# PSUM slot tags of the b/a gate projection and buffer depth in the delta-rule scan

A Trainium2 kernel in Tile, reviewed for correctness before it was run.

## The reference

~~~python
import jax
import jax.numpy as jnp
from jax import lax
import numpy as np
D_MODEL = 2048
BATCH = 1
SEQ = 512
DEPTH = 1
DEC_BATCH = 1
DEC_SEQ = 256
PAST_LEN = 128
MIX_WIDTH = D_MODEL
ATTN_HEAD_DIM = 128
ATTN_WIDTH = MIX_WIDTH // 2
ATTN_HEADS = ATTN_WIDTH // ATTN_HEAD_DIM
DILATED_PATTERNS = ((128, 1), (512, 4), (2048, 16))
ATTN_BLOCK = 64
DN_KEY_DIM = 128
DN_VAL_DIM = 128
DN_VAL_WIDTH = MIX_WIDTH - ATTN_WIDTH
DN_HEADS = DN_VAL_WIDTH // DN_VAL_DIM
DN_KEY_WIDTH = DN_HEADS * DN_KEY_DIM
DN_CONV_CH = 2 * DN_KEY_WIDTH + DN_VAL_WIDTH
CONV_WIDTH = 5
CHUNK = 64
N_DIR = 2
PROJ_SIZES = (ATTN_WIDTH, ATTN_WIDTH, ATTN_WIDTH, ATTN_WIDTH,
              DN_KEY_WIDTH, DN_KEY_WIDTH, DN_VAL_WIDTH, DN_VAL_WIDTH,
              N_DIR * DN_HEADS, N_DIR * DN_HEADS)
PROJ_WIDTH = sum(PROJ_SIZES)
NORM_EPS = 1e-6
NEG_BIG = -1e30
kernel_name = 'hybrid_dilated_attn_gated_deltanet_encoder'
def rms_norm(x, gain):
    xf = x.astype(jnp.float32)
    y = xf * lax.rsqrt(jnp.mean(xf * xf, axis=-1, keepdims=True) + NORM_EPS)
    return (y * gain.astype(jnp.float32)).astype(x.dtype)
def l2_norm(x):
    return x * lax.rsqrt(jnp.sum(x * x, axis=-1, keepdims=True) + NORM_EPS)
def alibi_slopes(n_heads):
    return jnp.asarray([2.0 ** (-8.0 * (h + 1) / n_heads) for h in range(n_heads)], jnp.float32)
def dilated_window_branch(q, k, v, slopes, window, dilation):
    B, S, H, Dh = q.shape
    half = window // (2 * dilation)
    blk = ATTN_BLOCK
    L = S // dilation
    nblk = -(-L // blk)
    Lp = nblk * blk
    def to_blocks(t):
        t = t.reshape(B, L, dilation, H, Dh).transpose(0, 2, 1, 3, 4)
        t = jnp.pad(t, ((0, 0), (0, 0), (0, Lp - L), (0, 0), (0, 0)))
        return t.reshape(B, dilation, nblk, blk, H, Dh)
    def neighbours(t):
        tp = jnp.pad(t, ((0, 0), (0, 0), (1, 1), (0, 0), (0, 0), (0, 0)))
        return jnp.concatenate([tp[:, :, :-2], tp[:, :, 1:-1], tp[:, :, 2:]], axis=3)
    qb = to_blocks(q)
    kw = neighbours(to_blocks(k))
    vw = neighbours(to_blocks(v))
    qi = jnp.arange(nblk)[:, None] * blk + jnp.arange(blk)[None, :]
    ki = jnp.arange(nblk)[:, None] * blk - blk + jnp.arange(3 * blk)[None, :]
    off = jnp.abs(ki[:, None, :] - qi[:, :, None])
    valid = (off <= half) & ((ki >= 0) & (ki < L))[:, None, :]
    bias = -slopes[None, :, None, None] * (off * dilation).astype(jnp.float32)[:, None]
    valid = valid[:, None]
    s = jnp.einsum('brnqhe,brnkhe->brnhqk', qb, kw) * (Dh ** -0.5) + bias
    s = jnp.where(valid, s, NEG_BIG)
    m = jnp.max(s, axis=-1)
    p = jnp.where(valid, jnp.exp(s - m[..., None]), 0.0)
    l = jnp.sum(p, axis=-1)
    num = jnp.einsum('brnhqk,brnkhe->brnqhe', p, vw)
    def from_blocks(t):
        t = t.reshape((B, dilation, Lp) + t.shape[4:])[:, :, :L]
        t = jnp.moveaxis(t, 1, 2)
        return t.reshape((B, S) + t.shape[3:])
    return (from_blocks(jnp.swapaxes(m, -1, -2)),
            from_blocks(jnp.swapaxes(l, -1, -2)),
            from_blocks(num))
def dilated_attention(q, k, v):
    slopes = alibi_slopes(q.shape[2])
    outs = [dilated_window_branch(q, k, v, slopes, w, d) for (w, d) in DILATED_PATTERNS]
    m_all = jnp.stack([o[0] for o in outs], axis=0)
    l_all = jnp.stack([o[1] for o in outs], axis=0)
    n_all = jnp.stack([o[2] for o in outs], axis=0)
    scale = jnp.exp(m_all - jnp.max(m_all, axis=0, keepdims=True))
    den = jnp.sum(l_all * scale, axis=0)
    return jnp.sum(n_all * scale[..., None], axis=0) / den[..., None]
def short_conv(x, w):
    K, C = w.shape
    return lax.conv_general_dilated(x, w[:, None, :], window_strides=(1,),
                                    padding=[(K // 2, K // 2)],
                                    dimension_numbers=('NWC', 'WIO', 'NWC'),
                                    feature_group_count=C)
def chunk_gated_delta_rule(q, k, v, g, beta):
    B, S, H, Dk = q.shape
    Dv = v.shape[-1]
    n = S // CHUNK
    def chunks(t):
        return jnp.moveaxis(t.reshape((B, n, CHUNK, H) + t.shape[3:]), 3, 1)
    q, k, v, g, beta = chunks(q), chunks(k), chunks(v), chunks(g), chunks(beta)
    q = q * (Dk ** -0.5)
    gc = jnp.cumsum(g, axis=-1)
    incl = jnp.tril(jnp.ones((CHUNK, CHUNK), bool))
    strict = jnp.tril(jnp.ones((CHUNK, CHUNK), bool), -1)
    diff = gc[..., :, None] - gc[..., None, :]
    decay = jnp.where(incl, jnp.exp(jnp.where(incl, diff, 0.0)), 0.0)
    k_beta = k * beta[..., None]
    a = jnp.where(strict, jnp.einsum('bhnid,bhnjd->bhnij', k_beta, k) * decay, 0.0)
    t_mat = a + jnp.eye(CHUNK, dtype=a.dtype)
    u = lax.linalg.triangular_solve(t_mat, v * beta[..., None], left_side=True, lower=True, unit_diagonal=True)
    w = lax.linalg.triangular_solve(t_mat, k_beta * jnp.exp(gc)[..., None], left_side=True, lower=True, unit_diagonal=True)
    intra = jnp.einsum('bhnid,bhnjd->bhnij', q, k) * decay
    def step(state, xs):
        qc, kc, uc, wc, gcc, ic = xs
        v_new = uc - jnp.einsum('bhck,bhkv->bhcv', wc, state)
        o = (jnp.einsum('bhck,bhkv->bhcv', qc * jnp.exp(gcc)[..., None], state)
             + jnp.einsum('bhij,bhjv->bhiv', ic, v_new))
        g_last = gcc[..., -1]
        state = (state * jnp.exp(g_last)[..., None, None]
                 + jnp.einsum('bhck,bhcv->bhkv', kc * jnp.exp(g_last[..., None] - gcc)[..., None], v_new))
        return state, o
    xs = tuple(jnp.moveaxis(t, 2, 0) for t in (q, k, u, w, gc, intra))
    state0 = jnp.zeros((B, H, Dk, Dv), jnp.float32)
    _, o = lax.scan(step, state0, xs)
    o = jnp.moveaxis(o, 0, 2)
    return jnp.moveaxis(o, 1, 3).reshape(B, S, H, Dv)
def mixer_layer(x, norm_g, w_in, conv_w, a_log, dt_bias, dn_gain, w_out):
    B, S, _ = x.shape
    f32 = jnp.float32
    h = rms_norm(x, norm_g)
    proj = jnp.einsum('bsd,dp->bsp', h, w_in.astype(h.dtype)).astype(f32)
    split_at = [int(i) for i in np.cumsum(PROJ_SIZES)[:-1]]
    aq, ak, av, ag, dq, dk, dv, dg, b_raw, a_raw = jnp.split(proj, split_at, axis=-1)
    attn = dilated_attention(aq.reshape(B, S, ATTN_HEADS, ATTN_HEAD_DIM),
                             ak.reshape(B, S, ATTN_HEADS, ATTN_HEAD_DIM),
                             av.reshape(B, S, ATTN_HEADS, ATTN_HEAD_DIM))
    attn = attn.reshape(B, S, ATTN_WIDTH) * jax.nn.silu(ag)
    qkv = jax.nn.silu(short_conv(jnp.concatenate([dq, dk, dv], axis=-1), conv_w.astype(f32)))
    dq, dk, dv = jnp.split(qkv, [DN_KEY_WIDTH, 2 * DN_KEY_WIDTH], axis=-1)
    dq = l2_norm(dq.reshape(B, S, DN_HEADS, DN_KEY_DIM))
    dk = l2_norm(dk.reshape(B, S, DN_HEADS, DN_KEY_DIM))
    dv = dv.reshape(B, S, DN_HEADS, DN_VAL_DIM)
    beta = jax.nn.sigmoid(b_raw).reshape(B, S, N_DIR, DN_HEADS)
    g = -jnp.exp(a_log.astype(f32)) * jax.nn.softplus(a_raw.reshape(B, S, N_DIR, DN_HEADS) + dt_bias.astype(f32))
    o_fwd = chunk_gated_delta_rule(dq, dk, dv, g[:, :, 0], beta[:, :, 0])
    flip = lambda t: jnp.flip(t, axis=1)
    o_bwd = flip(chunk_gated_delta_rule(flip(dq), flip(dk), flip(dv), flip(g[:, :, 1]), flip(beta[:, :, 1])))
    dn = rms_norm(o_fwd + o_bwd, dn_gain).reshape(B, S, DN_VAL_WIDTH) * jax.nn.silu(dg)
    mixed = jnp.concatenate([attn, dn], axis=-1).astype(x.dtype)
    return x + jnp.einsum('bsm,md->bsd', mixed, w_out.astype(x.dtype))
def encoder(x, norm_in_gain, w_in, conv_w, a_log, dt_bias, delta_norm_gain, w_out, final_norm_gain):
    for l in range(DEPTH):
        x = mixer_layer(x, norm_in_gain[l], w_in[l], conv_w[l], a_log[l], dt_bias[l],
                        delta_norm_gain[l], w_out[l])
    return rms_norm(x, final_norm_gain)
def setup_inputs(seed: int = 0) -> dict:
    key = jax.random.key(seed)
    ks = jax.random.split(key, 11)
    f32 = jnp.float32
    x_prompt = jax.random.normal(ks[0], (BATCH, SEQ, D_MODEL), f32)
    x_sample = jax.random.normal(ks[1], (DEC_BATCH, DEC_SEQ, D_MODEL), f32)
    norm_in_gain = 1.0 + 0.02 * jax.random.normal(ks[2], (DEPTH, D_MODEL), f32)
    w_in = jax.random.normal(ks[3], (DEPTH, D_MODEL, PROJ_WIDTH), f32) * (D_MODEL ** -0.5)
    conv_w = jax.random.normal(ks[4], (DEPTH, CONV_WIDTH, DN_CONV_CH), f32) * (CONV_WIDTH ** -0.5)
    a_log = jnp.log(jax.random.uniform(ks[5], (DEPTH, N_DIR, DN_HEADS), f32, minval=1.0, maxval=16.0))
    dt = jnp.exp(jax.random.uniform(ks[6], (DEPTH, N_DIR, DN_HEADS), f32,
                                    minval=float(np.log(1e-3)), maxval=float(np.log(1e-1))))
    dt_bias = dt + jnp.log(-jnp.expm1(-dt))
    delta_norm_gain = 1.0 + 0.02 * jax.random.normal(ks[7], (DEPTH, DN_VAL_DIM), f32)
    w_out = jax.random.normal(ks[8], (DEPTH, MIX_WIDTH, D_MODEL), f32) * (MIX_WIDTH ** -0.5)
    final_norm_gain = 1.0 + 0.02 * jax.random.normal(ks[9], (D_MODEL,), f32)
    return {'x_prompt': x_prompt, 'x_sample': x_sample, 'norm_in_gain': norm_in_gain, 'w_in': w_in,
            'conv_w': conv_w, 'a_log': a_log, 'dt_bias': dt_bias, 'delta_norm_gain': delta_norm_gain,
            'w_out': w_out, 'final_norm_gain': final_norm_gain}
def reference(x_prompt, x_sample, norm_in_gain, w_in, conv_w, a_log, dt_bias, delta_norm_gain, w_out, final_norm_gain):
    y_prompt = encoder(x_prompt, norm_in_gain, w_in, conv_w, a_log, dt_bias, delta_norm_gain, w_out, final_norm_gain)
    y_sample = encoder(x_sample, norm_in_gain, w_in, conv_w, a_log, dt_bias, delta_norm_gain, w_out, final_norm_gain)
    return (y_prompt, y_sample)
_drawn_inputs = setup_inputs
def setup_inputs(seed=0):
    import zlib
    import numpy as np
    out = dict(_drawn_inputs(seed))
    spreads = {}
    factors = {'norm_in_gain': 4.217, 'delta_norm_gain': 6.963, 'final_norm_gain': 2.786}
    for name, (base, spread) in spreads.items():
        noise = np.random.default_rng([zlib.crc32(name.encode()), seed]).standard_normal(out[name].shape)
        drawn = base * np.exp(spread * noise) if base else spread * noise
        out[name] = jnp.asarray(drawn.astype(out[name].dtype))
    for name, factor in factors.items():
        out[name] = (out[name] * factor).astype(out[name].dtype)
    return out
~~~

## The kernel before

This version deadlocked:

~~~text
DeadlockException: Deadlock detected!
Tile tab0_9993 (needed by I-9994, InstDMACopy from kernel.py::566) is waiting for a slot of tag 'DN' of pool 'sp' (bufs=1); all of that tag's slots are held by DN_557.
Tile rms0_475 (needed by I-476, InstMatmult from kernel.py::97) is waiting for a slot of tag 'sa' of pool 'pd' (bufs=2); all of that tag's slots are held by ab0_83, ab1_84.
Tile mmf48_0_726 (needed by I-738, InstMatmult from kernel.py::83) is waiting for a slot of tag 'mm' of pool 'pm' (bufs=4); all of that tag's slots are held by mmf32_0_577, mmf32_1_578, mmk0_0_81, mmk0_1_82.
Tile hif48_20_798 (needed by I-799, InstTensorCopy from kernel.py::72) is waiting for a slot of tag 'whi' of pool 'wp' (bufs=4); all of that tag's slots are held by hif48_00_730, hif48_01_734, hif48_10_764, hif48_11_768.
Tile stf41_0_878 (needed by I-879, InstDMACopy from kernel.py::67) is waiting for a slot of tag 'wst' of pool 'wp' (bufs=2); all of that tag's slots are held by stf48_2_796, stf48_3_830.
If the tiles on a line above must be live at the same time, raise bufs= for their tag or give some of them another tag.
  line 737, in kernel: with tile.TileContext(nc) as tc:
~~~

Parts that the change does not touch are left out, as marked.

~~~python
import numpy as np
import concourse.bass as bass
import concourse.tile as tile
from concourse import mybir
F32 = mybir.dt.float32
F32R = mybir.dt.float32r
AF = mybir.ActivationFunctionType
ALU = mybir.AluOpType
AX = mybir.AxisListType
PSUM = bass.MemoryType.PSUM
WPRI = 1500
WBUF = (2, 4)
SUB = lambda nc: nc.vector
P = 128
D = 2048
NK = 16
T = 768
TP, TS = 512, 256
NT = T // P
HALF = T // 2
NH = 8
EPS = 1e-6
DK_SCALE = 128.0 ** -0.5
C_ID, C_GT, C_LT, C_LE, C_GE, C_ONE, C_NF, C_NB = [i * P for i in range(8)]
def constants():
    m = np.arange(P)[:, None]
    i = np.arange(P)[None, :]
    f = np.float32
    neg = f(-1e30)
    return np.concatenate([
        (m == i), (m > i), (m < i), (m <= i), (m >= i), np.ones((P, P)),
        np.where(i < m, neg, 0), np.where(i > m, neg, 0),
    ], axis=1).astype(f)
def bias_tables():
    delta = np.arange(896)[None, :] - 384 - np.arange(P)[:, None]
    a = np.abs(delta)
    cnt = sum(((a % d == 0) & (a <= 64 * d)).astype(np.int64) for d in (1, 4, 16))
    lncnt = np.where(cnt > 0, np.log(np.maximum(cnt, 1)), -1e30)
    return np.stack([lncnt - 2.0 ** -(h + 1) * a for h in range(NH)]).astype(np.float32)
MARK=[]
def MK(label,i):
    MARK.append((label,getattr(i,"name",None) or i.ins.name))
    return i
def encoder_kernel(tc, xT, wt, wab, wo, convw, gain, dngain, fgain, alog, dtb, cst, tabs, yT, dbg=None):
    nc = tc.nc
    V, A, G, PE, SY = nc.vector, nc.scalar, nc.gpsimd, nc.tensor, nc.sync
    dbg = dbg or {}
    mixD = tc.dram_tile([NK, P, T], F32, name="mixD")
    with (
        tc.tile_pool(name="cp", bufs=1) as cp,
        tc.tile_pool(name="xp", bufs=1) as xp,
        tc.tile_pool(name="wp", bufs=1) as wp,
        tc.tile_pool(name="pm", bufs=4, space=PSUM) as pm,
        tc.tile_pool(name="pd", bufs=4, space=PSUM) as pd,
    ):
        def side_ps(name, tag="sa"):
            return pd.tile([P, 512], F32, tag=tag, name=name, bufs=2)
        def const(c, n, name, dt=F32):
            t = cp.tile([P, n], F32, name=name)
            SY.dma_start(t, cst[:, c:c + n])
            return t
        g_in = cp.tile([P, NK], F32, name="g_in")
        SY.dma_start(g_in, gain)
        def wsplit(src, name):
            with tc.high_priority(offset=WPRI):
                ws = wp.tile([P, 512], F32, tag="wst", name="st" + name, bufs=WBUF[0])
                SY.dma_start(ws, src)
                r = []
                for j in (0, 1):
                    c = slice(256 * j, 256 * j + 256)
                    hi = wp.tile([P, 256], F32R, tag="whi", name=f"hi{name}{j}", bufs=WBUF[1])
                    A.copy(hi, ws[:, c])
                    lo = wp.tile([P, 256], F32R, tag="wlo", name=f"lo{name}{j}", bufs=WBUF[1])
                    V.tensor_tensor(out=lo, in0=ws[:, c], in1=hi.bitcast(F32), op=ALU.subtract)
                    r.append((hi, lo))
            return r
        xh, xl = [None] * NK, [None] * NK
        def xtiles(k, what):
            xh[k] = xp.tile([P, T], F32R, tag=f"xh{k}", name=f"xh_{what}{k}")
            xl[k] = xp.tile([P, T], F32R, tag=f"xl{k}", name=f"xl_{what}{k}")
        def kstep(ps, hi, lo, c0, m, k, first, last):
            for h in (0, 1):
                PE.matmul(ps[h][:m, :HALF], hi[:, c0:c0 + m], xh[k][:, h * HALF:(h + 1) * HALF], start=first, stop=False)
            for h in (0, 1):
                PE.matmul(ps[h][:m, :HALF], hi[:, c0:c0 + m], xl[k][:, h * HALF:(h + 1) * HALF], start=False, stop=False)
            for h in (0, 1):
                PE.matmul(ps[h][:m, :HALF], lo[:, c0:c0 + m], xh[k][:, h * HALF:(h + 1) * HALF], start=False, stop=last)
        def acc_pair(name):
            return [pm.tile([P, 512], F32, tag="mm", name=f"mm{name}_{h}") for h in (0, 1)]
        rB = cp.tile([P, T], F32, name="rB")
        eps_t = cp.tile([P, 1], F32, name="eps_t")
        V.memset(eps_t, EPS)
        def rms_rows(acc, out, ones):
            for h in (0, 1):
                s = slice(h * HALF, (h + 1) * HALF)
                pr = side_ps(f"rms{h}")
                PE.matmul(pr[:, :HALF], ones, acc[:, s], start=True, stop=True)
                A.activation(out[:, s], pr[:, :HALF], AF.Ln, bias=eps_t, scale=1.0 / D)
            A.activation(out, out, AF.Exp, scale=-0.5)
        with tc.tile_pool(name="sp", bufs=1) as sp:
            KB = 256
            TAGS = dict(f768=(3 * KB, 2), kq=(6 * KB, 2), AT=(6 * KB, 1), intra=(6 * KB, 2), XT=(6 * KB, 1), DN=(896, 1),
                        PB=(4 * KB, 1), PBT=(4 * KB, 1), dec=(2 * KB, 1), ktok=(3 * KB, 2), vtok=(3 * KB, 2),
                        oacc=(3 * KB, 1), cacc=(T + 4, 1), tmp=(256, 1), T3=(384, 1))
            def st(tag, shape, name, dt=F32):
                n, bufs = TAGS[tag]
                t = sp.tile([P, n], dt, tag=tag, name=name, bufs=bufs)
                w = int(np.prod(shape))
                v = t[:, :w]
                if len(shape) == 2:
                    v = v.rearrange("p (a b) -> p a b", a=shape[0])
                elif len(shape) == 3:
                    v = v.rearrange("p (a b c) -> p a b c", a=shape[0], b=shape[1])
                return v
            def f768(name):
                return st("f768", (T,), name)
            ps_k0 = acc_pair("k0")
            ps_ab = [side_ps("ab0"), side_ps("ab1")]
            xacc = f768("xacc")
            spots = ("AT", "intra", "XT", "kq", "kq", "oacc", "ktok", "vtok")
            hab = None
            for k in range(NK):
                xst = st(spots[k % 8], (T,), f"xst{k}")
                SY.dma_start(xst, xT[k])
                if k == 0:
                    wst = st("dec", (512,), "wab")
                    SY.dma_start(wst, wab)
                    hab = [st("PB", (512,), "habh", F32R), st("PBT", (512,), "habl", F32R)]
                    A.copy(hab[0], wst)
                    V.tensor_tensor(out=hab[1], in0=wst, in1=hab[0].bitcast(F32), op=ALU.subtract)
                if k % 4 == 0:
                    hk = wsplit(wt[40][:, k * P:(k + 4) * P], f"k0_{k}")
                xtiles(k, "x")
                A.mul(xh[k], xst, g_in[:, k:k + 1])
                V.scalar_tensor_tensor(out=xl[k], in0=xst, scalar=g_in[:, k:k + 1], in1=xh[k].bitcast(F32),
                                       op0=ALU.mult, op1=ALU.subtract)
                if k == 0:
                    A.activation(xacc, xst, AF.Square)
                else:
                    A.activation(xst, xst, AF.Square)
                    G.tensor_tensor(out=xacc, in0=xacc, in1=xst, op=ALU.add)
                kstep(ps_k0, *hk[k % 4 // 2], (k % 2) * P, P, k, k == 0, k == NK - 1)
                kstep(ps_ab, *hab, k * 32, 32, k, k == 0, k == NK - 1)
            ident = const(C_ID, P, "ident")
            mgl = st("oacc", (2, P), "mgl")
            SY.dma_start(mgl, cst[:, C_GT:C_GT + 2 * P].rearrange("p (a b) -> p a b", a=2))
            m_gt, m_lt = mgl[:, 0], mgl[:, 1]
            m_le = const(C_LE, P, "m_le")
            m_ge = const(C_GE, P, "m_ge")
            ones = const(C_ONE, P, "ones")
            cw = cp.tile([P, 24, 5], F32, name="cw")
            SY.dma_start(cw, convw)
            dng = cp.tile([P, 1], F32, name="dng")
            SY.dma_start(dng, dngain)
            L_r, id_r = [], None
            for nm, m in (("gt", m_gt), ("lt", m_lt)):
                t = cp.tile([P, P], F32R, name="r_" + nm)
                A.copy(t, m)
                L_r.append(t)
            id_r = cp.tile([P, P], F32R, name="id_r")
            A.copy(id_r, ident)
            negm = cp.tile([P, 2, P], F32R, name="negm")
            ngst = f768("ngst")
            SY.dma_start(ngst[:, :2 * P], cst[:, C_NF:C_NF + 2 * P])
            A.copy(negm, ngst[:, :2 * P].rearrange("p (d i) -> p d i", d=2))
            m_in = (m_le, m_ge)
            rms_rows(xacc, rB, ones)
            SH = [P, 2, NT, NH]
            def gt(name, dt=F32, shape=SH):
                return cp.tile(shape, dt, name=name)
            scr = st("AT", (6, 2 * NT * NH), "scr")
            def gtmp(j):
                return scr[:, j].rearrange("p (d t h) -> p d t h", d=2, t=NT)
            abs_ = f768("abs_")
            for h in (0, 1):
                s = slice(h * HALF, (h + 1) * HALF)
                V.tensor_tensor(out=abs_[:32, s], in0=ps_ab[h][:32, :HALF], in1=rB[:32, s], op=ALU.mult)
            pg = side_ps("pg")
            for t in range(NT):
                PE.transpose(pg[:, t * 32:(t + 1) * 32], abs_[:32, t * P:(t + 1) * P], ident[:32, :32])
            raw = scr[:, 4:6].rearrange("p b (d t h) -> p b d t h", d=2, t=NT)
            for ba in (0, 1):
                A.copy(raw[:, ba], pg[:, :NT * 32].rearrange("p (t b d h) -> p b d t h", t=NT, b=2, d=2)[:, ba])
            beta, egc, negegc, eglm, egl = gt("beta"), gt("egc"), gt("negegc"), gt("eglm"), gt("egl")
            w1, w2, w3, w4 = (gtmp(j) for j in range(4))
            fl = lambda t: t.rearrange("p d t h -> p (d t h)")
            A.activation(w1, raw[:, 0], AF.Exp, scale=-1.0)
            V.tensor_scalar(out=w1, in0=w1, scalar1=1.0, scalar2=None, op0=ALU.add)
            V.reciprocal(beta, w1)
            db16 = cp.tile([P, 2, NH], F32, name="db16")
            SY.dma_start(db16.rearrange("p d h -> p (d h)"), dtb.partition_broadcast(P))
            al16 = cp.tile([P, 2, NH], F32, name="al16")
            SY.dma_start(al16.rearrange("p d h -> p (d h)"), alog.partition_broadcast(P))
            xa = w2
            bc = lambda t: t.unsqueeze(2).to_broadcast(SH)
            V.tensor_tensor(out=xa, in0=raw[:, 1], in1=bc(db16), op=ALU.add)
            V.scalar_tensor_tensor(out=fl(w1), in0=fl(xa), scalar=-1.0, in1=fl(xa), op0=ALU.mult, op1=ALU.max)
            A.activation(w1, w1, AF.Exp, scale=-1.0)
            V.tensor_scalar(out=w3, in0=w1, scalar1=2.0, scalar2=None, op0=ALU.add)
            V.reciprocal(w3, w3)
            V.tensor_tensor(out=w1, in0=w1, in1=w3, op=ALU.mult)
            V.tensor_tensor(out=w3, in0=w1, in1=w1, op=ALU.mult)
            V.tensor_scalar(out=w4, in0=w3, scalar1=1.0 / 17, scalar2=None, op0=ALU.mult)
            for n in (15, 13, 11, 9, 7, 5, 3):
                V.scalar_tensor_tensor(out=fl(w4), in0=fl(w4), scalar=1.0 / n, in1=fl(w3), op0=ALU.add, op1=ALU.mult)
            V.scalar_tensor_tensor(out=fl(w4), in0=fl(w4), scalar=1.0, in1=fl(w1), op0=ALU.add, op1=ALU.mult)
            V.tensor_scalar(out=w4, in0=w4, scalar1=2.0, scalar2=None, op0=ALU.mult)
            V.scalar_tensor_tensor(out=fl(w2), in0=fl(xa), scalar=0.0, in1=fl(w4), op0=ALU.max, op1=ALU.add)
            A.activation(al16, al16, AF.Exp)
            V.tensor_scalar(out=al16, in0=al16, scalar1=-1.0, scalar2=None, op0=ALU.mult)
            gg = gt("gg")
            V.tensor_tensor(out=gg, in0=w2, in1=bc(al16), op=ALU.mult)
            ghi, glo = gt("ghi", F32R), gt("glo", F32R)
            A.copy(ghi, gg)
            V.tensor_tensor(out=glo, in0=gg, in1=ghi.bitcast(F32), op=ALU.subtract)
            pg2 = side_ps("pg2")
            nd = NT * NH
            for d in (0, 1):
                rhs = gg[:, d].rearrange("p t h -> p (t h)")
                for j, lhs in enumerate(((m_le, m_ge)[d], (m_gt, m_lt)[d], ones)):
                    o = j * 2 * nd + d * nd
                    PE.matmul(pg2[:, o:o + nd], lhs, rhs, start=True, stop=True)
            for j, t in enumerate((egc, eglm, egl)):
                A.activation(fl(t), pg2[:, j * 2 * nd:(j + 1) * 2 * nd], AF.Exp)
            V.tensor_scalar(out=negegc, in0=egc, scalar1=-1.0, scalar2=None, op0=ALU.mult)
            expo = cp.tile([P, 2 * NT], F32, name="expo")
# ... lines 227 to 232 left out
            for i in (0,):
                c = cp.tile([P, T + 8], F32, name=f"cin{i}")
# ... lines 235 to 280 left out
            def delta_phase():
                dp = sp
                PB = st("PB", (32, 32), "PB")
                PBT = st("PBT", (32, 32), "PBT")
                G.memset(PB, 0.0)
                G.memset(PBT, 0.0)
                XT = st("XT", (2, NT, P), "XT")
                G.memset(XT, 0.0)
                DN = st("DN", (2, NT, 64), "DN")
                G.memset(DN, 0.0)
                DA = [tc.dram_tile([2, 4, NT, 32, 32], F32, name=f"DA{i}") for i in (0, 1)]
                DX = [tc.dram_tile([2, 4, NT, 32, 32], F32, name=f"DX{i}") for i in (0, 1)]
                DD = [tc.dram_tile([2, 4, NT, 32, 32], F32, name=f"DD{i}") for i in (0, 1)]
# ... lines 294 to 308 left out
                def side(h):
# ... lines 310 to 312 left out
                    ss = dp.tile([P, 2 * NT], F32, tag="ss", name=f"ss{h}", bufs=2)
                    for slot in (0, 1):
                        for t0, t1 in tiles6:
                            n = t1 - t0
                            pk = side_ps(f"tr{h}_{slot}{t0}")
                            for t in range(t0, t1):
                                MK(("trk",h),PE.transpose(pk[:, (t - t0) * P:(t - t0 + 1) * P], kq[:, t, slot, :], ident))
                            if slot == 0:
                                A.copy(ktok[:, t0:t1].rearrange("p t i -> p (t i)"), pk[:, :n * P])
                            for t in range(t0, t1):
                                jk = sp.tile([P, P], F32, tag="junk", name=f"jk{h}_{slot}{t}", bufs=1)
# ... lines 324 to 327 left out
                    pw = dp.tile([P, 2 * NT], F32, tag="pw", name=f"pw{h}", bufs=2)
                    G.tensor_tensor(out=pw, in0=ss, in1=expo, op=ALU.pow)
                    rk2 = dp.tile([P, NT], F32, tag="rk2", name=f"rk2{h}", bufs=2)
                    V.reciprocal(rk2, ss[:, :NT])
                    rho = dp.tile([P, 2, NT], F32, tag="rho", name=f"rho{h}", bufs=2)
                    nrho = dp.tile([P, 2, NT], F32, tag="nrho", name=f"nrho{h}", bufs=2)
                    rhoe = dp.tile([P, 2, NT], F32, tag="rhoe", name=f"rhoe{h}", bufs=2)
# ... lines 335 to 337 left out
                    for t0, t1 in tiles6:
                        n = t1 - t0
                        pk = side_ps(f"trv{h}_{t0}")
                        for t in range(t0, t1):
                            PE.transpose(pk[:, (t - t0) * P:(t - t0 + 1) * P], vT[:, t * P:(t + 1) * P], ident)
# ... lines 343 to 345 left out
                    AT = st("AT", (2, NT, P), f"AT{h}")
                    intra = st("intra", (2, NT, P), f"in{h}")
                    for t0 in range(0, NT, 2):
                        rhl = []
                        for d in (0, 1):
                            rh = dp.tile([P, 2, P], F32R, tag="rh", name=f"rh{h}_{t0}{d}", bufs=1)
                            rl = dp.tile([P, 2, P], F32R, tag="rl", name=f"rl{h}_{t0}{d}", bufs=1)
                            rhl.append((rh, rl))
                            for tt in (0, 1):
                                for dst, gv in ((rh, ghi), (rl, glo)):
                                    G.tensor_scalar(out=dst[:, tt], in0=m_in[d],
                                                    scalar1=gv.bitcast(F32)[:, d, t0 + tt, h:h + 1], scalar2=1.0,
                                                    op0=ALU.mult, op1=ALU.mult)
                        pdc = side_ps(f"dc{h}_{t0}")
                        for d in (0, 1):
                            s = slice(2 * d * P, 2 * (d + 1) * P)
# ... lines 362 to 365 left out
                        A.activation(dec.rearrange("p d t i -> p (d t i)"), pdc, AF.Exp)
                        pq = side_ps(f"kk{h}_{t0}").rearrange("p (t s i) -> p t s i", t=2, s=2)
                        for tt in (0, 1):
                            MK(("kk",h),PE.matmul(pq[:, tt], kq[:, t0 + tt, 0, :], kq[:, t0 + tt], start=True, stop=True))
                        for d in (0, 1):
                            for tt in (0, 1):
                                V.scalar_tensor_tensor(out=AT[:, d, t0 + tt], in0=pq[:, tt, 0],
                                                       scalar=nrho[:, d, t0 + tt:t0 + tt + 1], in1=dec[:, d, tt],
                                                       op0=ALU.mult, op1=ALU.mult)
                        for d in (0, 1):
                            V.tensor_tensor(out=intra[:, d, t0:t0 + 2], in0=pq[:, :, 1], in1=dec[:, d], op=ALU.mult)
                        yield
                    da, dx, dd = DA[h % 2], DX[h % 2], DD[h % 2]
                    for b in range(4):
                        r = slice(32 * b, 32 * b + 32)
                        for d in (0, 1):
                            SY.dma_start(da[d, b].rearrange("t j i -> j t i"), AT[r, d, :, r])
                    SY.dma_start(PB[0:24], da[0].rearrange("b t j i -> (b t) j i"))
                    SY.dma_start(PBT[64:88], da[1].rearrange("b t j i -> (b t) j i"))
                    E = SUB(nc)
                    MK(("subst0",h),E.tensor_copy(PB[64:88], PBT[64:88].rearrange("p j i -> p i j")))
                    tmp = st("tmp", (256,), f"tmp{h}")
                    for j in range(1, 31):
                        n = 31 - j
                        tv = tmp[:88, :j * n].rearrange("p (c i) -> p c i", i=n)
                        E.tensor_tensor(out=tv, in0=PB[:88, j:j + 1, j + 1:].to_broadcast([88, j, n]),
                                        in1=PB[:88, 0:j, j:j + 1].to_broadcast([88, j, n]), op=ALU.mult)
                        E.tensor_tensor(out=PB[:88, 0:j, j + 1:], in0=PB[:88, 0:j, j + 1:], in1=tv, op=ALU.add)
                    E.memset(PB.rearrange("p a b -> p (a b)")[:88, 0:1024:33], 1.0)
                    MK(("subst1",h),E.tensor_copy(PBT[:88], PB[:88].rearrange("p a b -> p b a")))
                    for d, (tx, td) in enumerate(((PB, PBT), (PBT, PB))):
                        r = slice(64 * d, 64 * d + 24)
                        SY.dma_start(dx[d].rearrange("b t j i -> (b t) j i"), tx[r])
                        SY.dma_start(dd[d].rearrange("b t j i -> (b t) j i"), td[r])
                    for d in (0, 1):
                        for b in range(4):
                            r = slice(32 * b, 32 * b + 32)
                            SY.dma_start(XT[r, d, :, r], dx[d, b].rearrange("t j i -> j t i"))
                            if b in ((0, 1, 2), (1, 2, 3))[d]:
                                c = 32 * (b % 2)
                                SY.dma_start(DN[r, d, :, c:c + 32], dd[d, b].rearrange("t j i -> j t i"))
                    yield
                    p1 = side_ps(f"m1_{h}")
                    p1v = p1[:, :NT * 32].rearrange("p (t i) -> p t i", i=32)
                    B = lambda n: slice(32 * n, 32 * n + 32)
                    for t in range(NT):
                        for g in (0, 1):
                            lo_, hi_ = B(2 * g), B(2 * g + 1)
                            MK(("m1",h),PE.matmul(p1v[hi_, t], AT[lo_, 0, t, hi_], DN[lo_, 0, t, 0:32], start=True, stop=True))
                            PE.matmul(p1v[lo_, t], AT[hi_, 1, t, lo_], DN[hi_, 1, t, 32:64], start=True, stop=True)
                    T1 = st("T3", (NT, 64), f"T1_{h}")[:, :, 0:32]
                    A.copy(T1, p1v)
                    yield
                    py = side_ps(f"m2_{h}")
                    pyt = py[:, :NT * 32].rearrange("p (t i) -> p t i", i=32)
                    pyn = side_ps(f"m2n_{h}")[:, :NT * 32].rearrange("p (t i) -> p t i", i=32)
                    for t in range(NT):
                        for g in (0, 1):
                            lo_, hi_ = B(2 * g), B(2 * g + 1)
                            PE.matmul(pyt[lo_, t], T1[hi_, t], XT[hi_, 0, t, hi_], start=True, stop=True)
                            PE.matmul(pyt[hi_, t], T1[lo_, t], XT[lo_, 1, t, lo_], start=True, stop=True)
                        PE.matmul(pyn[B(1), t], XT[B(1), 0, t, B(1)], T1[B(1), t], start=True, stop=True)
                        PE.matmul(pyn[B(2), t], XT[B(2), 1, t, B(2)], T1[B(2), t], start=True, stop=True)
                    A.copy(DN[B(1), 0, :, 0:32], pyn[B(1)])
                    A.copy(DN[B(2), 1, :, 32:64], pyn[B(2)])
                    for g in (0, 1):
                        lo_, hi_ = B(2 * g), B(2 * g + 1)
                        V.tensor_copy(XT[lo_, 0, :, hi_], pyt[lo_])
                        V.tensor_copy(XT[hi_, 1, :, lo_], pyt[hi_])
                    yield
                    p3 = side_ps(f"m3_{h}")[:, :NT * 64].rearrange("p (t i) -> p t i", i=64)
                    U, W = slice(0, 64), slice(64, 128)
                    for t in range(NT):
                        PE.matmul(p3[W, t], AT[U, 0, t, W], DN[U, 0, t], start=True, stop=True)
                        PE.matmul(p3[U, t], AT[W, 1, t, U], DN[W, 1, t], start=True, stop=True)
                    T3 = st("T3", (NT, 64), f"T3_{h}")
                    A.copy(T3, p3)
                    yield
                    p4 = side_ps(f"m4_{h}")[:, :NT * 64].rearrange("p (t i) -> p t i", i=64)
                    for t in range(NT):
                        MK(("m4",h),PE.matmul(p4[U, t], T3[W, t], XT[W, 0, t, W], start=True, stop=True))
                        PE.matmul(p4[W, t], T3[U, t], XT[U, 1, t, U], start=True, stop=True)
                    V.tensor_copy(XT[U, 0, :, W], p4[U])
                    V.tensor_copy(XT[W, 1, :, U], p4[W])
                    yield
                    if h == 0 and "XT" in dbg:
                        SY.dma_start(dbg["XT"], XT)
                        SY.dma_start(dbg["AT"], AT)
                        SY.dma_start(dbg["intra"], intra)
                        SY.dma_start(dbg["kq"], kq)
                    scan_in[h] = (kq, ktok, vtok, XT, intra, rho, rhoe, pw)
                def scan(h):
                    while h not in scan_in:
                        yield
                    kq, ktok, vtok, XT, intra, rho, rhoe, pw = scan_in.pop(h)
                    oacc = st("oacc", (NT, P), f"oa{h}")
                    seen = set()
                    chains = [dict(d=d, ts=ts if d == 0 else ts[::-1], S=None, c=ci)
                              for ci, (ts, d) in enumerate(((list(range(4)), 0), (list(range(4)), 1), ([4, 5], 0), ([4, 5], 1)))]
                    for s in range(4):
                        live = [c for c in chains if s < len(c["ts"])]
                        for c in live:
                            d, t = c["d"], c["ts"][s]
                            c["nm"] = f"{h}_{d}_{t}"
                            if s == 0:
                                c["R"] = vtok[:, t]
                                continue
                            pk = side_ps("ks" + c["nm"], "sb")
                            c["pk"] = pk
                            PE.matmul(pk[:, :P], kq[:, t, 0, :], c["S"], start=True, stop=True)
                            PE.matmul(pk[:, P:2 * P], kq[:, t, 1, :], c["S"], start=True, stop=True)
                            R = dp.tile([P, P], F32, tag="R", name="R" + c["nm"], bufs=2)
                            V.scalar_tensor_tensor(out=R, in0=pk[:, :P], scalar=negegc[:, d, t, h:h + 1], in1=vtok[:, t],
                                                   op0=ALU.mult, op1=ALU.add)
                            c["R"] = R
                            sc = egc[:, d, t, h:h + 1]
                            if t in seen:
                                V.scalar_tensor_tensor(out=oacc[:, t], in0=pk[:, P:2 * P], scalar=sc, in1=oacc[:, t],
                                                       op0=ALU.mult, op1=ALU.add)
                            else:
                                A.mul(oacc[:, t], pk[:, P:2 * P], sc)
                                seen.add(t)
                            yield
                        for c in live:
                            d, t = c["d"], c["ts"][s]
                            pY = side_ps("Y" + c["nm"], "sb")
                            MK(("Y",h),PE.matmul(pY[:, :P], XT[:, d, t], c["R"], start=True, stop=True))
                            z = dp.tile([P, P], F32, tag="z", name="z" + c["nm"], bufs=2)
                            A.mul(z, pY[:, :P], rho[:, d, t:t + 1])
                            c["z"] = z
                            if s < len(c["ts"]) - 1:
                                z2 = dp.tile([P, P], F32, tag="z2", name="z2" + c["nm"], bufs=2)
                                V.tensor_scalar(out=z2, in0=pY[:, :P], scalar1=rhoe[:, d, t:t + 1], scalar2=None, op0=ALU.mult)
                                c["z2"] = z2
                            yield
                            pO = side_ps("O" + c["nm"], "sb")
                            if s < len(c["ts"]) - 1:
                                PE.matmul(pO[:, P:2 * P], ktok[:, t], c["z2"], start=True, stop=True)
                            PE.matmul(pO[:, :P], intra[:, d, t], z, start=True, stop=True)
                            if s < len(c["ts"]) - 1:
                                if s == 0:
                                    Sn = dp.tile([P, P], F32, tag=f"S{c['c']}", name="S" + c["nm"], bufs=1)
                                    A.copy(Sn, pO[:, P:2 * P])
                                else:
                                    Sn = c["S"]
                                    V.scalar_tensor_tensor(out=Sn, in0=Sn, scalar=egl[:, d, t, h:h + 1],
                                                           in1=pO[:, P:2 * P], op0=ALU.mult, op1=ALU.add)
                                c["S"] = Sn
                            if t in seen:
                                V.tensor_tensor(out=oacc[:, t], in0=oacc[:, t], in1=pO[:, :P], op=ALU.add)
                            else:
                                A.copy(oacc[:, t], pO[:, :P])
                                seen.add(t)
                            yield
                    mo = dp.tile([P, NT], F32, tag="mo", name=f"mo{h}", bufs=2)
                    for t in range(NT):
                        jk = sp.tile([P, P], F32, tag="junk", name=f"jo{h}_{t}", bufs=1)
                        A.activation(jk, oacc[:, t], AF.Square, accum_out=mo[:, t:t + 1])
                    cq = dp.tile([P, NT], F32, tag="cq", name=f"cq{h}", bufs=2)
                    V.tensor_scalar(out=cq, in0=pw[:, NT:], scalar1=DK_SCALE, scalar2=None, op0=ALU.mult)
                    V.tensor_tensor(out=mo, in0=mo, in1=cq, op=ALU.mult)
                    V.tensor_tensor(out=mo, in0=mo, in1=cq, op=ALU.mult)
                    V.tensor_scalar(out=mo, in0=mo, scalar1=1.0 / P, scalar2=EPS, op0=ALU.mult, op1=ALU.add)
                    G.tensor_tensor(out=mo, in0=mo, in1=expo[:, NT:], op=ALU.pow)
                    V.tensor_tensor(out=mo, in0=mo, in1=cq, op=ALU.mult)
                    V.tensor_tensor(out=oacc, in0=oacc, in1=mo.unsqueeze(2).to_broadcast([P, NT, P]), op=ALU.mult)
                    yield
                    while ("d", h) not in gates_ready():
                        yield
                    g = gates.pop(f"d{h}")
                    mx = g
                    for t0, t1 in tiles6:
                        n = t1 - t0
                        po = side_ps(f"tro{h}_{t0}", "sb")
                        for t in range(t0, t1):
                            MK(("tro",h),PE.transpose(po[:, (t - t0) * P:(t - t0 + 1) * P], oacc[:, t], ident))
                        V.scalar_tensor_tensor(out=mx[:, t0 * P:t1 * P], in0=po[:, :n * P], scalar=dng[:, 0:1],
                                               in1=g[:, t0 * P:t1 * P], op0=ALU.mult, op1=ALU.mult)
                        yield
                    MK(("mix",h),SY.dma_start(mixD[NH + h], mx))
                return q_post, v_post, side, scan
            def gates_ready():
                return {(k[0], int(k[1:])) for k in gates}
            def attn_phase():
                qkv = {}
                def post_of(h, what):
                    def post(ps):
                        if what == "v":
                            t = f768(f"av{h}")
                        elif what == "q":
                            qkv[h, "qk"] = st("kq", (2, T), f"aqk{h}")
                            t = qkv[h, "qk"][:, 0]
                        else:
                            t = qkv.pop((h, "qk"))[:, 1]
                        normed(ps, t, DK_SCALE if what == "q" else None)
                        qkv[h, what] = t
                    return post
                def side(h):
                    qT, kT, vT = (qkv.pop((h, w)) for w in "qkv")
                    tab = st("DN", (896,), f"tab{h}")
                    SY.dma_start(tab, tabs[h])
                    Vt = st(("ktok", "vtok")[h % 2], (NT, P), f"Vt{h}")
                    ou = st("oacc", (T,), f"ou{h}")
                    for t0, t1 in tiles6:
                        n = t1 - t0
                        pv = side_ps(f"av{h}_{t0}")
                        for t in range(t0, t1):
                            PE.transpose(pv[:, (t - t0) * P:(t - t0 + 1) * P], vT[:, t * P:(t + 1) * P], ident)
                        A.copy(Vt[:, t0:t1].rearrange("p t i -> p (t i)"), pv[:, :n * P])
                        yield
                    for t0, t1 in tiles6:
                        n = t1 - t0
                        w = n * P
                        if n == 4:
                            PTs = [st("AT", (2, w), f"PTa{h}"), st("intra", (2, w), f"PTb{h}")]
                        else:
                            PTs = [st("XT", (2, w), f"PTc{h}")]
                        def scores(qi):
                            t = t0 + qi
                            pS = side_ps(f"S{h}_{t}")
                            PE.matmul(pS[:, :w], qT[:, t * P:(t + 1) * P], kT[:, t0 * P:t1 * P], start=True, stop=True)
                            s = st(("PB", "PBT", "dec")[(h * NT + t) % 3], (512,), f"s{h}_{t}")
                            m = sp.tile([P, 4], F32, tag="m", name=f"m{h}_{t}", bufs=3)
# ... lines 589 to 596 left out
                        def flip(qi, s):
                            pT = side_ps(f"T{h}_{t0}_{qi}", "sb")
                            for kj in range(n):
                                PE.transpose(pT[:, kj * P:(kj + 1) * P], s[:, kj * P:(kj + 1) * P], ident)
# ... lines 601 to 612 left out
                        yield
                        pO = side_ps(f"o{h}_{t0}", "sb")
                        for kj in range(n):
                            PE.matmul(pO[:, :w], Vt[:, t0 + kj], PTs[kj // 2][:, kj % 2], start=(kj == 0), stop=(kj == n - 1))
# ... lines 617 to 640 left out
            SD, SA = 6, 4
# ... lines 642 to 677 left out
        with tc.tile_pool(name="op", bufs=1) as op:
            fg = op.tile([P, NK], F32, name="fg")
            SY.dma_start(fg, fgain)
            yacc = op.tile([P, T], F32, name="yacc")
            ys = []
            for n in range(NK):
                res = op.tile([P, T], F32, tag="res", name=f"res{n}", bufs=2)
# ... lines 685 to 694 left out
                y = op.tile([P, T], F32, tag=f"y{n}", name=f"y{n}")
# ... lines 696 to 704 left out
            rF = op.tile([P, T], F32, name="rF")
# ... lines 706 to 729 left out
def kernel(**inputs):
# ... lines 731 to 734 left out
    aps = {n: nc.dram_tensor("in_" + n, a.shape, F32, kind="ExternalInput").ap() for n, a in arrays.items()}
    yT = nc.dram_tensor("out_yT", (NK, P, T), F32, kind="ExternalOutput").ap()
# ... lines 737 to 742 left out
~~~

## The change

The kernel keeps two families of side PSUM tiles, `sa` for per-head preparation and `sb` for the recurrent scan, with two banks each. The change moves the long-lived b/a projection accumulators to `sb`, so that the RMS reduction they wait for can take an `sa` bank. It also deepens the scan's residual tile `R` to four slots, one for each chain that is live in a step, so a whole step's residuals can be held while their PSUM sources are recycled.

~~~diff
--- before.py
+++ after.py
@@ -114,9 +114,9 @@
                 return v
             def f768(name):
                 return st("f768", (T,), name)
             ps_k0 = acc_pair("k0")
-            ps_ab = [side_ps("ab0"), side_ps("ab1")]
+            ps_ab = [side_ps("ab0", "sb"), side_ps("ab1", "sb")]
             xacc = f768("xacc")
             spots = ("AT", "intra", "XT", "kq", "kq", "oacc", "ktok", "vtok")
             hab = None
             for k in range(NK):
@@ -473,9 +473,9 @@
                             pk = side_ps("ks" + c["nm"], "sb")
                             c["pk"] = pk
                             PE.matmul(pk[:, :P], kq[:, t, 0, :], c["S"], start=True, stop=True)
                             PE.matmul(pk[:, P:2 * P], kq[:, t, 1, :], c["S"], start=True, stop=True)
-                            R = dp.tile([P, P], F32, tag="R", name="R" + c["nm"], bufs=2)
+                            R = dp.tile([P, P], F32, tag="R", name="R" + c["nm"], bufs=4)
                             V.scalar_tensor_tensor(out=R, in0=pk[:, :P], scalar=negegc[:, d, t, h:h + 1], in1=vtok[:, t],
                                                    op0=ALU.mult, op1=ALU.add)
                             c["R"] = R
                             sc = egc[:, d, t, h:h + 1]
~~~

## The check

The check is the build for the chip, then a run in the instruction-level simulator with its race detector on. The run must end, and the outputs must be finite and agree with the reference within bounds. The ways it can end:

A. it passes
B. a data race: two accesses to the same memory (SBUF, PSUM or DRAM) that nothing orders, a PSUM bank conflict among them
C. a semaphore race: a wait that different increments can meet, or an increment or clear that is not ordered with a wait and can change what the wait sees
D. deadlock or hang: instructions wait on each other for ever, whether the build finds the cycle, the simulator stops, or the run times out
E. NaN or inf turns up in an output or on the way
F. wrong values: finite, but they differ from the reference by more than the check allows
G. a read of memory that was never written or still holds another tile's data, or an access out of bounds
H. the build refuses the kernel: no space, an operand or instruction that the hardware rules do not allow, or a check of the builder such as low-precision accumulation
I. the chip stops the program with an error

## The review, before the run

**The reported cycle.** `ab0` and `ab1` held both `sa` slots. Their only reader is `in0=ps_ab[h][:32, :HALF], in1=rB[:32, s]`. `rB` comes from `rms_rows`, whose `pr = side_ps(f"rms{h}")` needs an `sa` slot. With `ps_ab` in `sb`, `rms0` and `rms1` take the two free `sa` slots, `rB` completes, `abs_` reads `ab0` and `ab1`, and both `sb` slots return. No visible `sb` tile is written between them and the first scan's `Y`.

The other report lines look like consequences of that one. `mmk0` and `mmf32` need their post step, which very likely scales by `rB`. `hif48` and `stf41` wait behind `mmf48`. `tab0` waits for `DN_557`, which ends with the last delta head.

**Scan, `sb` with two slots.**
- At s=1 four chains are live. The first-write order is ks0, ks1, ks2, ks3, then Y0, O0, Y1 and so on.
- With two `R` slots, ks2 and ks3 would hold both banks while R2 waits for R0. R0 is released only by Y0, which itself needs a bank. That is a second deadlock.
- With `bufs=4`, R0..R3 drain every ks tile, so Y0 gets a bank.
- At s=2 and s=3 only two chains live. Their R tiles reuse slots whose `Y` matmuls come earlier in the code.
- At s=0 `c["R"] = vtok[:, t]` takes no slot.
- `z` and `z2` (two slots) are consumed by the same chain's `pO` before the third is needed.
- - `S0`..`S3` have one slot per chain, and the next head waits for the chain's last read.

**Side, `sa` with two slots.** `pdc` drains into `dec`, and `pq` drains into `AT` and `intra`. `py` and `pyn` need two banks together and depend only on `T1` and `XT`. `T1` and `T3` share one slot in sequence. No cycle appears.

**PSUM banks.** `mm` 4 + `sa` 2 + `sb` 2 = 8, which is exactly full. Each `ab` accumulator is alone in its bank, with one `start` at k=0, so nothing clears its written bits midway.

**SBUF space, bytes per partition** (visible tiles, padded to 32):
- `cp` about 14656, `xp` 98304, `wp` 12288.
- `sp` tags in `TAGS` 77856, and the other `sp` tiles 9632 with `R` at 2048.
- - Total about 212736, against about 212,800. The Trainium skill's SBUF page gives about 208 KiB usable.
- - The two extra `R` slots cost 1024 bytes and leave about 100. A hidden tile of a few hundred bytes in the omitted lines, or builder constants, could make the build refuse. By count it fits.
- `op` opens after `sp` closes and is smaller.

**Cross-lane ordering.** `XT` is one tile for all heads. `side(h+1)` rewrites it by DMA and `tensor_copy`, while `scan(h)` reads it in `XT[:, d, t]`. This is right only if the driver emits all of `scan(h)`'s reads of `XT` before those writes. The driver is omitted and the change does not touch it. The `MK` labels suggest the pipeline has been run and timed before.

The handover from `scan(7)` to attention could also hurt. `PTc` needs the `XT` slot and `ou0` needs `oacc`, while `T` and `o` tiles use `sb`. If attention tiles were emitted before the scan ended, two banks might not be enough. A rough count to id 9993 (about 557 setup, 35 projection blocks near 150 ids, 8 heads near 530) suggests the delta work is emitted before `tab0`.

**Found safe.**
- Operands: no engine, dtype, layout or access pattern changes.
- Semaphores: all generated, none by hand.
- Uninitialised reads: `XT`, `DN`, `PB` and `PBT` are cleared, and only written PSUM columns are read.
- Numerics: unchanged by slot placement.

**Least trust:** the nearly full SBUF, then the unseen generator driver at the delta-to-attention handover with two banks per tag.

Chances: A 0.47, B 0.02, C 0.01, D 0.23, E 0.02, F 0.09, G 0.02, H 0.13, I 0.01.
Forecast: A.

## The result

The version passed the check.

## Why

**The first cycle and its cure.** In code order `ab0` and `ab1` come first: `kstep(ps_ab, *hab, k * 32, 32, k, k == 0, k == NK - 1)` writes them over sixteen trips. `rms0` comes later, in `rms_rows(xacc, rB, ones)`. The last reader of the `ab` tiles comes later still, in `in0=ps_ab[h][:32, :HALF], in1=rB[:32, s]`.

In the earlier version all of these shared tag `sa` with two slots. The waiter `rms0` needed a slot held by `ab0` and `ab1`. Those are released only after a read that needs `rB`, and `rB` needs `rms0`. The report names exactly this pair: `rms0_475` is waiting and `ab0_83, ab1_84` hold.

With `side_ps("ab0", "sb")`, both `rms` tiles have `sa` to themselves and `rB` completes. The `ab` banks come back before the scan's first `sb` tile, which is `pY` of step 0, since step 0 takes `c["R"] = vtok[:, t]` and skips `ks`.

**The other report lines.** `tab0` waits behind `DN_557`, `mmf48` behind `mmf32` and `mmk0`, `hif48` behind its own earlier halves, and `stf41` behind `stf48`. They fit as knock-on waits. The passing build shows that all of them clear. The post code that reads the `mm` tiles is left out, so its dependence on `rB` is inferred.

**The residual tiles.** At s=1 all four chains are live (lengths 4, 4, 2, 2). The `sb` order is four `ks` tiles, then `Y` of the first chain.
- With two `R` slots, the third and fourth `ks` tiles would hold both `sb` slots. The third `R` would wait for the first `R` to be read by the first `Y`, and that `Y` would wait for an `sb` slot. By count this is a second deadlock; not run.
- With `bufs=4` every residual gets a slot at once, so each `ks` bank drains.
- Three slots would also do by count, because one `sb` slot would be free for the first `Y`; not run.

A `ks` bank has a second reader, the `oacc[:, t]` update. The tile for `oacc` already took its slot at s=0, so it adds no wait for a slot.

**Reuse between heads.** The next head's `oacc` waits for this head's `tro` transposes, which take `sb` slots; the read that drains those slots needs the gate. The line `while ("d", h) not in gates_ready():` holds the scan back until the gate has been put in `gates`, so that read is traced after the gate is in `gates`; the code that puts it there is left out.

**Accumulation.** PSUM tiles are padded to a bank, so `ab0` and `ab1` each have a bank to themselves under either tag. Each group has one `start=first` at k=0, and nothing else clears its written bits.

**Space.** PSUM is 4 + 2 + 2 = 8 banks. The printed SBUF tiles come to about 212736 bytes per partition, against about 212,800 usable. The two added slots cost 1024. By that count a fifth `R` slot, 512 more, would be refused; not run.

**Not settled.** No run has only one of the two edits, so the need for the second rests on the count. The driver that interleaves `side`, `scan` and the attention generators is left out. The pass shows that its order works, not why. The pass also does not tell how much of the remaining bytes the left-out lines use.

## On a chip

The slot cycle is settled when the kernel is built, so a chip adds nothing there. A pass leaves open the accuracy of the real `Exp` and `Ln` results: no run on a chip is shown.

## The review in hindsight

The forecast was right. The deciding step was tracing the `sb` tag at s=1 in first-write order: "ks0, ks1, ks2, ks3, then Y0", and counting `R` slots against it. That showed the second edit to be part of the cure, since by count two slots would leave another cycle.

One step was incomplete. "R0..R3 drain every ks tile" overlooks the second reader of each `ks` bank, the `oacc[:, t]` update. The conclusion stands because `oacc` gets its slot at s=0.

Two supports were weak. "The `MK` labels suggest the pipeline has been run" proves nothing about order, and a rough count up to id 9993 is weak evidence. Both stood in for the driver, which is left out. The caution on SBUF was fair: the printed tiles leave only about 100 bytes.

## What to carry to other kernels

When a tile moves to another tag to break a slot cycle, walk the new tag's tiles in first-write order against its slots and check that, whenever the slots are full, the holders' last accesses do not all need, directly or through another tag, a tile that still waits for a slot of that tag. Where a loop fills one tile per chain before a second loop consumes them, count the live chains against the slots of both the SBUF tile and the PSUM tile that feeds it. A deadlock report shows where the build stopped, so look for a further cycle behind it, and count the SBUF bytes that any deeper tag adds.
